# Two gated attention layers (sliding-window, then latent plus differential) with final norm

A Trainium2 kernel in Tile, and a series of changes to it. Each change is traced through the code, then its result is given.

The kernel takes 512 tokens of width 2048 through two layers, keeping activations as 16 transposed slices of 128 features. Each fp32 operand of a projection is split into an F32R high part, copied by ScalarE, and a low part, subtracted by VectorE, and each projection product is three matmuls added in one PSUM accumulation. `Weights` streams weight units a few slots ahead of the matmuls, while `Flow` keeps posted low halves, deferred steps and attention pieces and issues them between projection units. The waits between engines come from the accesses to each tile, and a tile slot is reused once all accessors of the earlier tile are done. `phase` additionally keeps the listed engines in code order: ACT, PE and DVE during the opening loop, and for most later phases ACT alone.

## The inputs

The reference program's inputs, by name, type and shape:

~~~text
x: float32 [1, 512, 2048]
rel_bias: float32 [32, 32]
swa_norm: float32 [1, 2048]
swa_w_in: float32 [1, 2048, 4608]
swa_q_gain: float32 [1, 64]
swa_k_gain: float32 [1, 64]
swa_sinks: float32 [1, 32]
swa_w_out: float32 [1, 2048, 2048]
rwkv_norm: float32 [0, 2048]
rwkv_mix: float32 [0, 6, 2048]
rwkv_w_in: float32 [0, 4, 2048, 2048]
rwkv_w0: float32 [0, 2048]
rwkv_w_lora1: float32 [0, 2048, 96]
rwkv_w_lora2: float32 [0, 96, 2048]
rwkv_a0: float32 [0, 2048]
rwkv_a_lora1: float32 [0, 2048, 96]
rwkv_a_lora2: float32 [0, 96, 2048]
rwkv_k_k: float32 [0, 2048]
rwkv_k_a: float32 [0, 2048]
rwkv_r_k: float32 [0, 32, 64]
rwkv_gn_w: float32 [0, 2048]
rwkv_gn_b: float32 [0, 2048]
rwkv_w_out: float32 [0, 2048, 2048]
mlstm_norm: float32 [0, 2048]
mlstm_w_in: float32 [0, 2048, 8208]
mlstm_b_i: float32 [0, 8]
mlstm_b_f: float32 [0, 8]
mlstm_h_gain: float32 [0, 8, 256]
mlstm_w_out: float32 [0, 2048, 2048]
fox_norm: float32 [0, 2048]
fox_w_in: float32 [0, 2048, 8224]
fox_b_f: float32 [0, 32]
fox_q_gain: float32 [0, 64]
fox_k_gain: float32 [0, 64]
fox_w_out: float32 [0, 2048, 2048]
meta_tokens_2: float32 [16, 2048]
attn_norm_w_2: float32 [1, 2048]
w_in_2: float32 [1, 2048, 5952]
diff_lambda_2: float32 [1, 4, 64]
diff_subln_w_2: float32 [1, 128]
mla_q_norm_w_2: float32 [1, 512]
w_uq_2: float32 [1, 512, 1536]
mla_kv_norm_w_2: float32 [1, 256]
w_ukv_2: float32 [1, 256, 2048]
w_out_2: float32 [1, 2048, 2048]
final_norm_w_2: float32 [2048]
~~~

## The kernel

This version passes the check below. Parts that the changes do not touch are left out, as marked.

~~~python
from contextlib import ExitStack
import math
import concourse.bass as bass
import concourse.tile as tile
from concourse import mybir
from concourse._compat import with_exitstack
from concourse.masks import make_identity
F32 = mybir.dt.float32
F32R = mybir.dt.float32r
ACTF = mybir.ActivationFunctionType
ALU = mybir.AluOpType
AX = mybir.AxisListType
PSUM = bass.MemoryType.PSUM
DRAM = bass.MemoryType.DRAM
D = 2048
KT = 16
S = 512
NTB = 4
META = 16
LK = S + META
HALF = LK // 2
EPS = 1e-6
BIG = 1e30
ZROW = 384
LAM0 = 0.8 - 0.6 * math.exp(0.0)
def f32(ap):
    return ap.bitcast(F32)
@with_exitstack
def mixer_kernel(ctx, tc, x, rel_bias, swa_norm, w_in1, q_gain, k_gain, sinks, w_out1,
# ... lines 30 to 32 left out
    class Pools:
        def __init__(self):
            self.open = {}
        def __call__(self, name, bufs=1, side=None, space=None):
            kw = dict(name=name, bufs=bufs)
            if side:
                kw["side"] = side
            if space is not None:
                kw["space"] = space
            else:
                kw["reuse_waits"] = "tile"
            cm = tc.tile_pool(**kw)
            p = cm.__enter__()
            self.open[name] = cm
            return p
        def close(self, *names):
            for n in names:
                self.open.pop(n).__exit__(None, None, None)
    in_order = []
    def phase(engines):
        while in_order:
            in_order.pop().__exit__(None, None, None)
        if engines:
            in_order.append(tc.manual_schedule(engines=engines))
            in_order[0].__enter__()
    ACT, DVE, PE = mybir.EngineType.Activation, mybir.EngineType.DVE, mybir.EngineType.PE
    phase({ACT, PE, DVE})
    P = Pools()
    dram = P("dram", space=DRAM)
    const = P("const", side="left")
# ... lines 63 to 66 left out
    def pj():
        return ps_pj.tile([128, 512], F32, tag="pj", name="pj")
    def tpt():
        return ps_tp.tile([128, 4, 128], F32, tag="tp", name="tp")
# ... lines 71 to 78 left out
    ot1_d = dram.tile([KT, 128, S], F32, name="ot1_d")
    ot2_d = dram.tile([KT, 128, S], F32, name="ot2_d")
    x1_d = dram.tile([S, D], F32, name="x1_d")
    bm_d = dram.tile([32, 128 * 385], F32, name="bm_d")
    rs_d = dram.tile([32, 128], F32, name="rs_d")
    def rsqrt_mean(o, ss, n, rows=128):
        w = ss.shape[1]
        nc.gpsimd.tensor_scalar(out=o, in0=ss, scalar1=1.0 / n, scalar2=EPS,
                                op0=ALU.mult, op1=ALU.add)
        nc.gpsimd.tensor_tensor(out=o, in0=o, in1=mhalf[:rows, :w], op=ALU.pow)
    def mm(o, l, r, start, stop):
        nc.tensor.matmul(o, lhsT=l, rhs=r, start=start, stop=stop)
    class Weights:
        def __init__(self):
            self.raws = []
            self.units = []
            self.nr = 0
            self.nu = 0
            self.nl = 0
            self.raw_t = {}
            self.pool, self.wb = wp, WB
            self.hl = {}
        def chunk(self, src, nk, kper, width, ndma=2):
            per = kper * ndma
            base = len(self.units)
            for r in range(0, nk, per):
                n = min(per, nk - r)
                self.raws.append((src, r, n, width))
                for i in range(r, r + n, kper):
                    m = min(kper, nk - i)
                    self.units.append((len(self.raws) - 1, (i - r) * width, m * width))
            return base, kper, width
        def load(self, r):
            src, k0, n, width = self.raws[r]
            raw = wp.tile([128, 1024], F32, tag="raw", name="raw", bufs=RAWB)
# ... lines 114 to 124 left out
        def high(self, u):
            while self.nu < len(self.units) and self.nu <= u:
                r, o, n = self.units[self.nu]
                while self.nr < len(self.raws) and self.nr <= r + RAWB - 2:
                    self.load(self.nr)
                    self.nr += 1
                h = self.pool.tile([128, 512], F32R, tag="wh", name="wh", bufs=self.wb)
                nc.scalar.activation(out=h[:, :n], in_=self.raw_t[r][:, o:o + n], func=ACTF.Copy)
                self.hl[self.nu] = [h, None]
                self.nu += 1
        def low(self, u):
            while self.nl < len(self.units) and self.nl <= u:
                self.high(self.nl)
                r, o, n = self.units[self.nl]
                h = self.hl[self.nl][0]
                l = self.pool.tile([128, 512], F32R, tag="wl", name="wl", bufs=self.wb)
                nc.vector.tensor_tensor(out=l[:, :n], in0=self.raw_t[r][:, o:o + n], in1=f32(h[:, :n]),
                                        op=ALU.subtract)
                self.hl[self.nl][1] = l
                self.nl += 1
        def get(self, ch, k, kmin=None):
            base, kper, width = ch
            u = base + k // kper
            lim = base + (k if kmin is None else kmin) // kper + self.wb - 1
            self.low(u)
            if self.nl < self.nu:
                self.low(min(self.nl, lim))
            else:
                self.high(min(self.nu, lim))
            h, l = self.hl[u]
            o = (k % kper) * width
            return h[:, o:o + width], l[:, o:o + width]
    RAWB, WB = 3, 4
    W = Weights()
    class Flow:
        def __init__(self):
            self.later = []
            self.posts = []
            self.extra = []
            self.done = set()
            self.credit = 0.0
            self.rate = 0.0
        def defer(self, n, fn):
            self.later.append([n, fn])
        def post(self, fn):
            self.posts.append(fn)
        def run_posts(self):
            while self.posts:
                self.posts.pop(0)()
# ... lines 174 to 182 left out
        def unit(self):
# ... lines 184 to 188 left out
            while self.credit >= 1.0 and self.extra:
# ... lines 190 to 192 left out
                self.credit -= 1.0
        def plan(self, need, units):
            n = 0
            for nd, fn in self.extra:
                if nd == need:
                    break
                n += 1
            self.rate = n / units
        def pump(self):
            need, fn = self.extra.pop(0)
            assert need is None or need in self.done, need
            self.run_posts()
            fn()
        def require(self, tag):
            while tag not in self.done:
                self.pump()
        def flush_later(self):
            while self.later:
                d = min(self.later, key=lambda d: d[0])
                self.later.remove(d)
                self.run_posts()
                d[1]()
            self.run_posts()
        def flush(self):
            self.flush_later()
            while self.extra:
                self.pump()
            self.flush_later()
    F = Flow()
    def split(h, l, src, scale=None):
        kw = {} if scale is None else {"scale": scale}
        nc.scalar.activation(out=h, in_=src, func=ACTF.Copy, **kw)
        def low():
            if scale is None:
                nc.vector.tensor_tensor(out=l, in0=src, in1=f32(h), op=ALU.subtract)
            else:
                nc.vector.scalar_tensor_tensor(
                    out=l, in0=src, scalar=scale, in1=f32(h), op0=ALU.mult, op1=ALU.subtract)
        F.post(low)
    def k_order(nk, nb):
        if nk < 6 or nb == 1:
            return [(k, b, k) for k in range(nk) for b in range(nb)]
        o = [(k, b) for b in range(nb) for k in (0, 1)]
# ... lines 236 to 248 left out
    def proj_t(ch, nk, items, keep=False):
        for k, b, km in k_order(nk, len(items)):
            cols, parts, evac = items[b]
            wh, wl = W.get(ch, k, 0 if keep else km)
            a, l = wh[:, cols], wl[:, cols]
            for o, rhs in parts:
                mm(o, a, rhs(k)[0], k == 0, False)
            for o, rhs in parts:
                mm(o, a, rhs(k)[1], False, False)
            for o, rhs in parts:
                mm(o, l, rhs(k)[0], False, k == nk - 1)
            if k == nk - 1:
                evac()
            F.unit()
# ... lines 263 to 293 left out
    identr = const.tile([128, 128], F32R, name="identr")
    ident = f32(identr)
    mhalf = const.tile([128, 8], F32, name="mhalf")
    ones2 = const.tile([128, 2], F32, name="ones2")
    gcols = const.tile([128, 39], F32, name="gcols")
    nsink = const.tile([128, 32], F32, name="nsink")
    gkq = const.tile([128, 64], F32, name="gkq")
    rb2 = const.tile([128, LK], F32, name="rb2")
    rstd1 = const.tile([128, NTB], F32, name="rstd1")
    rstd2 = const.tile([128, NTB], F32, name="rstd2")
    mrstd = const.tile([128, 1], F32, name="mrstd")
    nlam = const.tile([128, 1], F32, name="nlam")
    G1, G2, GQ, GKV, GSUB = 0, 16, 32, 36, 38
    xa = P("xa", side="left")
    xh1 = xa.tile([128, KT, S], F32R, tag="h", name="xh1")
    xl1 = xa.tile([128, KT, S], F32R, tag="l", name="xl1")
    bvec = rb2[:32, :384]
    xs = P("xs", side="right")
    def load_x(c, parts=1):
        t = xs.tile([128, NTB, 512], F32, tag="x", name="xcol", bufs=3)
        n = 512 // parts
        for i in range(parts):
            o = c * 512 + i * n
            nc.sync.dma_start(out=t[:, :, i * n:(i + 1) * n],
                              in_=x[:, o:o + n].rearrange("(t p) c -> p t c", p=128))
        return t
    grow = xs.tile([39, 128], F32, name="grow")
# ... lines 321 to 324 left out
    xc = [xs.tile([128, NTB, 512], F32, tag="x", name="xcol", bufs=3)]
# ... lines 326 to 330 left out
    warm = xs.tile([128, 1], F32, name="warm")
    nc.gpsimd.memset(warm, 0.0)
    nc.scalar.activation(out=warm, in_=warm, func=ACTF.Exp)
    eye = xs.tile([128, 128], F32, name="eye")
    make_identity(nc, eye)
    nc.vector.memset(mhalf, -0.5)
    nc.vector.memset(ones2, 1.0)
    nc.vector.tensor_copy(out=identr, in_=eye)
    kv_ps = [pj() for _ in range(NTB)]
    def warm_up(n):
        for i in range(n):
            nc.tensor.transpose(kv_ps[3][:, 0:128], ident, ident)
    warm_up(10)
    gps = tpt()
    nc.tensor.transpose(gps[:, 0, :16], grow[:16], ident[:16, :16])
    nc.vector.tensor_copy(out=gcols[:, 0:16], in_=gps[:, 0, :16])
    ss1 = xs.tile([128, NTB, 4], F32, name="ss1")
    def squares(xcol, c, ss, pool, t):
        junk = pool.tile([128, 512], F32, tag="junk", name="junk", bufs=1)
        nc.scalar.activation(out=junk, in_=xcol[:, t, :], func=ACTF.Square,
                             accum_out=ss[:, t, c:c + 1])
    def x_to_t(xcol, c, i, xh, xl, off, gbase, alt=False):
        k = 4 * c + i
        tp = ps_sc.tile([128, 4, 128], F32, tag="sc", name="xtp") if alt else tpt()
        for t in range(NTB):
            nc.tensor.transpose(tp[:, t, :], xcol[:, t, i * 128:(i + 1) * 128], ident)
        split(xh[:, k, off:off + S], xl[:, k, off:off + S],
              tp.rearrange("p t c -> p (t c)"), gcols[:, gbase + k:gbase + k + 1])
    def row_bcast(dst, col, n=128):
        o = ps_sc.tile([128, 512], F32, tag="sc", name="rbps")
        nc.tensor.matmul(o[:, :n], lhsT=col[:n].to_broadcast([n, 128]), rhs=ident[:n, :n],
                         start=True, stop=True)
        nc.scalar.activation(out=dst, in_=o[:, :n], func=ACTF.Copy)
    bd = bm_d[0:1, 0:1]
    def misc_a():
        for r, ap in ((16, attn_norm), (32, qnorm), (36, kvnorm), (38, subln)):
            load_g(r, ap)
        srow = xs.tile([128, 32], F32, name="srow")
        nc.sync.dma_start(out=srow, in_=sinks[0].partition_broadcast(128))
        gq_t = xs.tile([128, 64], F32, name="gq_t")
        gk_t = xs.tile([128, 64], F32, name="gk_t")
        nc.sync.dma_start(out=gq_t, in_=q_gain[0].partition_broadcast(128))
        nc.sync.dma_start(out=gk_t, in_=k_gain[0].partition_broadcast(128))
        relt = xs.tile([32, 32], F32, name="relt")
        hot = xs.tile([32, 384], F32, name="hot")
        outm = xs.tile([32, 384], F32, name="outm")
# ... lines 377 to 379 left out
        lrow = xs.tile([128, 256], F32, name="lrow")
# ... lines 381 to 387 left out
    def misc_c():
        gps = tpt()
        nc.tensor.transpose(gps[:, 0, :39], grow, ident[:39, :39])
        nc.vector.tensor_copy(out=gcols[:, 16:39], in_=gps[:, 0, 16:39])
    def misc_b(srow, gq_t, gk_t, relt, hot, outm, lrow):
        nc.vector.tensor_scalar(out=nsink, in0=srow, scalar1=-1.0, scalar2=None, op0=ALU.mult)
        nc.vector.scalar_tensor_tensor(out=gkq, in0=gq_t, scalar=-0.125, in1=gk_t,
                                       op0=ALU.mult, op1=ALU.mult)
        bps = ps_sc.tile([128, 512], F32, tag="sc", name="bps")
        nc.tensor.matmul(bps[:32, :384], lhsT=relt, rhs=hot, start=True, stop=True)
        nc.vector.scalar_tensor_tensor(out=bvec, in0=bps[:32, :384], scalar=-1.0, in1=outm,
                                       op0=ALU.mult, op1=ALU.add)
        spread(0)
        ljunk = xs.tile([128, 64], F32, name="ljunk")
        ldot = xs.tile([128, 2], F32, name="ldot")
        for i in range(2):
            nc.vector.tensor_tensor(out=ljunk, in0=lrow[:, i * 128:i * 128 + 64],
                                    in1=lrow[:, i * 128 + 64:i * 128 + 128], op=ALU.mult)
            nc.vector.tensor_reduce(out=ldot[:, i:i + 1], in_=ljunk, axis=AX.X, op=ALU.add)
        nc.scalar.activation(out=ldot, in_=ldot, func=ACTF.Exp)
        nc.vector.tensor_tensor(out=nlam, in0=ldot[:, 1:2], in1=ldot[:, 0:1], op=ALU.subtract)
        nc.vector.tensor_scalar(out=nlam, in0=nlam, scalar1=-LAM0, scalar2=None, op0=ALU.add)
    sq_done = set()
    for c in range(1, 3):
        xc.append(load_x(c))
    x_to_t(xc[0], 0, 0, xh1, xl1, 0, G1)
    W.high(0)
    warm_up(5)
    F.run_posts()
    W.low(0)
    x_to_t(xc[0], 0, 1, xh1, xl1, 0, G1, True)
    for k in range(KT):
        if k == 2:
            xc.append(load_x(3))
            mi = misc_a()
        if k == 10:
            misc_b(*mi)
        if k == 11:
            misc_c()
        F.run_posts()
        W.get(c_kv, k)
        wh, wl = W.get(c_kv, k)
        nx = k + 2
        if 2 < nx < KT:
            x_to_t(xc[nx // 4], nx // 4, nx % 4, xh1, xl1, 0, G1, nx % 2 == 1)
        if 0 < k < 12:
            for q in range(min(16, k * 4 // 3 + 2)):
                if q not in sq_done:
                    sq_done.add(q)
                    squares(xc[q // 4], q // 4, ss1, xs, q % 4)
        if k == 13:
            ssr = xs.tile([128, NTB], F32, name="ssr")
            nc.vector.tensor_reduce(out=ssr, in_=ss1, axis=AX.X, op=ALU.add)
            rsqrt_mean(rstd1, ssr, D)
        F.run_posts()
        for b in range(NTB):
            ah = xh1[:, k, b * 128:(b + 1) * 128]
            al = xl1[:, k, b * 128:(b + 1) * 128]
            mm(kv_ps[b], ah, wh, k == 0, False)
            mm(kv_ps[b], ah, wl, False, False)
            mm(kv_ps[b], al, wh, False, k == KT - 1)
            if k == 0 and b == 1:
                x_to_t(xc[0], 0, 2, xh1, xl1, 0, G1)
            if b % 2:
                W.get(c_kv, k)
    P.close("xs")
    phase({ACT})
    p1 = P("p1", side="right")
    kth = p1.tile([128, 4, S], F32R, name="kth")
    ktl = p1.tile([128, 4, S], F32R, name="ktl")
    vt = [p1.tile([128, 4, 2, 64], F32R, name=f"v{t}") for t in range(NTB)]
    def hstat():
        return p1.tile([128, 8], F32, tag="st", name="st", bufs=4)
    def qn_t():
        return p1.tile([128, 512], F32, tag="qn", name="qn", bufs=4)
    def qs_t():
        return p1.tile([128, 8, 2, 64], F32R, tag="qs", name="qs", bufs=4)
    kn_all = p1.tile([128, 4, 256], F32, tag="p", name="kn_all", bufs=2)
# ... lines 466 to 506 left out
    def swa_bias(g):
        for i in range(2):
            b = p1.tile([128, 4, 256], F32, tag="bias", name="bias", bufs=4)
# ... lines 510 to 515 left out
    def swa_q(g):
        ps = [pj() for _ in range(NTB)]
        def evac(t):
            qn = qn_t()
            nc.scalar.activation(out=qn, in_=ps[t], func=ACTF.Copy, scale=rstd1[:, t:t + 1])
            sq = p1.tile([128, 512], F32, tag="sq", name="sq", bufs=1)
# ... lines 522 to 527 left out
            def norm():
                qn3 = qn.rearrange("p (h d) -> p h d", h=8)
                nc.gpsimd.tensor_tensor(out=qn3, in0=qn3, in1=st.unsqueeze(2).to_broadcast([128, 8, 64]),
                                        op=ALU.mult)
                qs = qs_t()
                split(qs[:, :, 0, :], qs[:, :, 1, :], qn3)
                qt = p1.tile([128, 8, 128], F32R, tag="qt", name="qt", bufs=6)
                qts[g, t] = qt
                def tr(i):
                    tp = tpt()
                    for h in range(4):
                        nc.tensor.transpose(tp[:, h, :].bitcast(F32R),
                                            qs[:, 4 * i + h].rearrange("p a b -> p (a b)"), identr)
                    if i == 0:
                        nc.scalar.activation(out=qt[:, 4 * i:4 * i + 4, :], in_=tp, func=ACTF.Copy)
                    else:
                        nc.vector.tensor_copy(out=qt[:, 4:8, :], in_=tp)
                    if i == 1:
                        F.done.add(("q", g, t))
                F.defer(6, lambda: tr(0))
                F.defer(6 + 1, lambda: tr(1))
            F.defer(2, stat)
            F.defer(13 + 3 * t, norm)
        proj_n(c_q[g], KT, lambda k, b: (xh1[:, k, b * 128:(b + 1) * 128],
                                         xl1[:, k, b * 128:(b + 1) * 128]), ps, evac)
    def swa_pieces():
        items = [(g, t, i) for g in range(4) for t in range(NTB) for i in range(2)]
        st = {}
        def s1(n, j):
# ... lines 557 to 559 left out
            if j == 0:
                st[n] = dict(
                    p=p1.tile([128, 4, 256], F32, tag="p", name="p", bufs=2),
                    nm=p1.tile([128, 4], F32, tag="nm", name="nm", bufs=3),
                    sm=p1.tile([128, 4], F32, tag="sm", name="sm", bufs=3))
# ... lines 565 to 571 left out
            sc = ps_sc.tile([128, 2, 256], F32, tag="sc", name="sc")
# ... lines 573 to 584 left out
            if j == 1:
                es = p1.tile([128, 4], F32, tag="es", name="es", bufs=3)
                st[n]["es"] = es
                nc.vector.tensor_tensor(out=es, in0=nm, in1=nsink[:, h0:h0 + 4], op=ALU.subtract)
                nc.scalar.activation(out=es, in_=es, func=ACTF.Exp)
        def norm(n):
            g, t, i = items[n]
            w = 128 if t == 0 else 256
            p, es, sm = st[n]["p"], st[n]["es"], st[n]["sm"]
            nc.vector.tensor_tensor(out=es, in0=es, in1=sm, op=ALU.add)
            nc.vector.reciprocal(out=es, in_=es)
            for b in range(4):
                nc.vector.tensor_scalar(out=p[:, b, :w], in0=p[:, b, :w], scalar1=es[:, b:b + 1],
                                        scalar2=None, op0=ALU.mult)
        def s2(n, kb):
            g, t, i = items[n]
            if kb == 0:
                st[n]["pth"] = p1.tile([128, 2, 512], F32R, tag="pth", name="pth", bufs=1)
                st[n]["ptl"] = p1.tile([128, 2, 512], F32R, tag="ptl", name="ptl", bufs=1)
            tp = tpt()
            for b in range(4):
                nc.tensor.transpose(tp[:, b, :], st[n]["p"][:, b, kb * 128:(kb + 1) * 128], ident)
            split(st[n]["pth"][:, kb, :], st[n]["ptl"][:, kb, :], tp.rearrange("p a b -> p (a b)"))
        def s3(n):
            g, t, i = items[n]
# ... lines 610 to 613 left out
            o = ps_tp.tile([128, 512], F32, tag="tp", name="pv")
# ... lines 615 to 618 left out
            tmp = p1.tile([64, 4, 128], F32, tag="otmp", name="otmp", bufs=1)
            nc.scalar.activation(out=tmp.rearrange("p a b -> p (a b)"), in_=o[64:128, :], func=ACTF.Copy)
            ot = p1.tile([128, 2, 128], F32, tag="ot", name="ot", bufs=2)
# ... lines 622 to 633 left out
        N = len(items)
        for n in range(N + 2):
            cur = n < N
            need = ("q", items[n][0], items[n][1]) if cur else None
            prev = 1 <= n <= N
            def first(n=n, cur=cur, prev=prev):
                if cur:
                    s1(n, 0)
# ... lines 642 to 660 left out
    def gate_evac(ps, rb, o, c, h, l, pool, wait):
        gs = pool.tile([128, 512], F32, tag="gs", name="gs", bufs=4)
        th = pool.tile([128, 512], F32, tag="th", name="th", bufs=4)
        nc.vector.tensor_tensor(out=gs, in0=ps, in1=rb, op=ALU.mult)
        nc.scalar.activation(out=th, in_=gs, func=ACTF.Tanh, scale=0.5)
        def rest():
            nc.vector.scalar_tensor_tensor(out=gs, in0=th, scalar=1.0, in1=gs, op0=ALU.add, op1=ALU.mult)
            nc.vector.scalar_tensor_tensor(out=gs, in0=o, scalar=c, in1=gs, op0=ALU.mult, op1=ALU.mult)
            split(h, l, gs)
        F.defer(wait, rest)
    og = {}
    def gate1(c):
        ps = [pj() for _ in range(4)]
        def load():
            og["o"] = og["gp"].tile([128, 4, S], F32, tag="oin", name="oin", bufs=2)
            nc.sync.dma_start(out=og["o"], in_=ot1_d[4 * c:4 * c + 4].rearrange("k p c -> p k c"))
        def evac(m):
            if c == 0 and m == 0:
                F.flush()
                P.close("p1")
                og["p"] = P("og1", side="right")
                og["h"] = og["p"].tile([128, KT, S], F32R, name="ogh1")
                og["l"] = og["p"].tile([128, KT, S], F32R, name="ogl1")
                og["gp"] = P("gp1", side="right")
                load()
            k = 4 * c + m
            gate_evac(ps[m], rb2[:, :S], og["o"][:, m, :], 0.5, og["h"][:, k, :], og["l"][:, k, :], og["gp"],
                      9 if c == 0 else 4)
        if c:
            F.defer(20, load)
        proj_t(c_g1[c], KT, [(slice(m * 128, (m + 1) * 128),
                              [(ps[m], lambda k: (xh1[:, k, :], xl1[:, k, :]))],
                              lambda m=m: evac(m)) for m in range(4)])
    for t in range(NTB):
        F.defer(12 + t, lambda t=t: row_bcast(rb2[:, t * 128:(t + 1) * 128], rstd1[:, t:t + 1]))
    F.rate = 1.1
    phase({ACT})
    for c in range(4):
        gate1(c)
    P.close("xa")
    xb = P("xb", side="left")
    xh2 = xb.tile([128, KT, LK], F32R, tag="h", name="xh2")
    xl2 = xb.tile([128, KT, LK], F32R, tag="l", name="xl2")
    XR = {}
    def open_xr():
# ... lines 706 to 708 left out
        XR["ss"] = XR["p"].tile([128, NTB, 4], F32, name="ss2")
        XR[0] = load_r(0)
        meta_in()
    def load_r(c):
        xr = XR["p"].tile([128, NTB, 512], F32, tag="xr", name="xr", bufs=2)
        nc.sync.dma_start(out=xr, in_=x[:, c * 512:(c + 1) * 512].rearrange("(t p) c -> p t c", p=128))
        return xr
    def meta_in():
        xr_p = XR["p"]
        mt = xr_p.tile([16, D], F32, name="mt")
        nc.sync.dma_start(out=mt, in_=meta)
        mss = xr_p.tile([16, 1], F32, name="mss")
        mjunk = xr_p.tile([16, D], F32, name="mjunk")
        def rest():
            nc.scalar.activation(out=mjunk, in_=mt, func=ACTF.Square, accum_out=mss)
            rsqrt_mean(mrstd[:16], mss, D, rows=16)
            mps = ps_tp.tile([128, KT, 16], F32, tag="tp", name="mps")
            for k in range(KT):
                nc.tensor.transpose(mps[:, k, :], mt[:, k * 128:(k + 1) * 128], ident[:16, :16])
            mg = xr_p.tile([128, KT, 16], F32, name="mg")
# ... lines 729 to 734 left out
    def out1(c):
# ... lines 736 to 749 left out
        def finish():
            ssr2 = XR["p"].tile([128, NTB], F32, name="ssr2")
# ... lines 752 to 771 left out
    def open_b2():
        P.close("xr", "og1")
        ms = P("ms", side="left")
        B2["cqh"] = ms.tile([128, 4, S], F32R, name="cqh")
        B2["cql"] = ms.tile([128, 4, S], F32R, name="cql")
        CW = 2 * LK + 128
        B2["ckh"] = ms.tile([128, CW], F32R, name="ckh")
        B2["ckl"] = ms.tile([128, CW], F32R, name="ckl")
        B2["kph"] = ms.tile([128, LK], F32R, name="kph")
        B2["kpl"] = ms.tile([128, LK], F32R, name="kpl")
        B2["qpt"] = ms.tile([128, 8, S], F32R, name="qpt")
        p2c = P("p2c", side="right")
        lat = P("lat", side="right")
        for nm_, shape, src in (
# ... lines 786 to 789 left out
            t = (p2c if shape[1] == LK else lat).tile(shape, F32, name=nm_)
            nc.sync.dma_start(out=t, in_=src)
            B2[nm_] = t
        B2["rsub"] = p2c.tile([128, 32], F32, name="rsub")
        B2["p2c"] = p2c
        B2["lat"] = lat
    def small(name, n=4, bufs=4):
        return B2["p2c"].tile([128, n], F32, tag="sm_" + name, name=name, bufs=bufs)
    def wide():
        return B2["p2c"].tile([128, LK], F32, tag="wide", name="wide", bufs=2)
    phase({})
    cq_ps = [pj() for _ in range(NTB)]
    def cq_evac(t):
        if t == 0:
# ... lines 804 to 806 left out
            B2["cqn"] = B2["lat"].tile([128, NTB, 512], F32, name="cqn")
# ... lines 808 to 826 left out
    ck_m = ps_tp.tile([128, 512], F32, tag="tp", name="ck_m")
    def ck_evac(b):
        lat = B2["lat"]
        if b == 0:
            B2["ckn"] = lat.tile([128, NTB + 1, 256], F32, name="ckn")
            B2["krn"] = lat.tile([128, NTB + 1, 2, 64], F32R, name="krn")
            B2["krl"] = lat.tile([128, NTB + 1, 2, 64], F32R, name="krl")
# ... lines 834 to 840 left out
        kr = lat.tile([128, 192], F32, tag="kr", name="kr", bufs=2)
# ... lines 842 to 863 left out
    def ck_tr(k):
# ... lines 865 to 871 left out
        tp = ps_sc.tile([128, 512], F32, tag="sc", name="cktp")
# ... lines 873 to 881 left out
    def kp_tr(e):
        src, dst = ((B2["krn"], B2["kph"]), (B2["krl"], B2["kpl"]))[e]
        tp = tpt()
        for t in range(NTB):
            nc.tensor.transpose(tp[:, t, :].bitcast(F32R), src[:, t].rearrange("p a b -> p (a b)"), identr)
        nc.scalar.activation(out=dst[:, META:], in_=tp.rearrange("p a b -> p (a b)"), func=ACTF.Copy)
        tp = ps_sc.tile([128, 512], F32, tag="sc", name="kptp")
        nc.tensor.transpose(tp[:, :16].bitcast(F32R),
                            src[:16, 4].rearrange("p a b -> p (a b)"), identr[:16, :16])
        nc.vector.tensor_copy(out=dst[:, :META], in_=tp[:, :16])
    proj_n(c_ck, KT, tok_m, [p_[:, :320] for p_ in ck_ps + [ck_m]], ck_evac)
    pe_ps = [pj() for _ in range(NTB)]
    def pe_evac(t):
        lat = B2["lat"]
        qc = lat.tile([128, 512], F32, tag="qc", name="qc", bufs=2)
        nc.scalar.activation(out=qc, in_=pe_ps[t], func=ACTF.Copy)
        q3 = qc.rearrange("p (h d) -> p h d", h=8)
        co = B2["cosq"][:, t, :].unsqueeze(1).to_broadcast([128, 8, 32])
        si = B2["sinq"][:, t, :].unsqueeze(1).to_broadcast([128, 8, 32])
        ra = lat.tile([128, 8, 64], F32, tag="ra", name="ra", bufs=2)
        rbt = lat.tile([128, 8, 64], F32, tag="rbt", name="rbt", bufs=1)
        nc.vector.tensor_tensor(out=ra[:, :, 0:32], in0=q3[:, :, 0:32], in1=co, op=ALU.mult)
        nc.vector.tensor_tensor(out=rbt[:, :, 0:32], in0=q3[:, :, 32:64], in1=si, op=ALU.mult)
        nc.vector.tensor_tensor(out=ra[:, :, 32:64], in0=q3[:, :, 0:32], in1=si, op=ALU.mult)
        nc.vector.tensor_tensor(out=rbt[:, :, 32:64], in0=q3[:, :, 32:64], in1=co, op=ALU.mult)
        nc.vector.tensor_tensor(out=ra[:, :, 0:32], in0=ra[:, :, 0:32], in1=rbt[:, :, 0:32], op=ALU.subtract)
        nc.vector.tensor_tensor(out=ra[:, :, 32:64], in0=ra[:, :, 32:64], in1=rbt[:, :, 32:64], op=ALU.add)
        qs = lat.tile([128, 8, 2, 64], F32R, tag="qps", name="qps", bufs=4)
        def rest():
            split(qs[:, :, 0, :], qs[:, :, 1, :], ra)
            for i in range(2):
                def tr(i=i):
                    tp = tpt()
                    for h in range(4):
                        nc.tensor.transpose(tp[:, h, :].bitcast(F32R),
                                            qs[:, 4 * i + h].rearrange("p a b -> p (a b)"), identr)
                    dst = B2["qpt"][:, 4 * i:4 * i + 4, t * 128:(t + 1) * 128]
                    if i == 0:
                        nc.scalar.activation(out=dst, in_=tp, func=ACTF.Copy)
                    else:
                        nc.vector.tensor_copy(out=dst, in_=tp)
                F.defer(5 + i, tr)
        F.defer(2 + 0 * t, rest)
    proj_n(c_pe, 4, lambda k, b: (B2["cqh"][:, k, b * 128:(b + 1) * 128],
                                  B2["cql"][:, k, b * 128:(b + 1) * 128]), pe_ps, pe_evac)
    def open_p2():
# ... lines 928 to 930 left out
        B2["edge"] = [B2["p2"].tile([128, 64], F32, name=f"edge{i}") for i in range(2)]
        for t in B2["edge"]:
            nc.gpsimd.memset(t, 0.0)
    def halves(src):
        return [lambda k: src(k, slice(0, HALF)), lambda k: src(k, slice(HALF, LK))]
    def xk(k, c):
        return xh2[:, k, c], xl2[:, k, c]
# ... lines 938 to 941 left out
    def mla_proj(h):
        p2 = B2["p2"]
        if h:
            F.require(("s1", "m", h - 1))
        qh = p2.tile([128, S], F32R, tag="mqh", name="mqh", bufs=1)
        ql = p2.tile([128, S], F32R, tag="mql", name="mql", bufs=1)
        kh = p2.tile([128, LK], F32R, tag="mkh", name="mkh", bufs=1)
        kl = p2.tile([128, LK], F32R, tag="mkl", name="mkl", bufs=1)
        cq_, ckv = c_m[h]
        pq = pj()
        proj_t(cq_, 4, [(slice(0, 128), [(pq, lambda k: (B2["cqh"][:, k, :], B2["cql"][:, k, :]))],
                         lambda: split(qh, ql, pq))])
        pk = [pj(), pj()]
        hv = halves(ckx)
        def kev():
            for i in range(2):
                c = slice(i * HALF, (i + 1) * HALF)
                split(kh[:, c], kl[:, c], pk[i][:, :HALF], -1.0)
        proj_t(ckv, 2, [(slice(0, 128), [(pk[i][:, :HALF], hv[i]) for i in range(2)], kev)], keep=h % 2 == 0)
        if h % 2 == 0:
            if h:
                F.require(("s3", "m", h - 1))
            vh = p2.tile([128, 5, 2, 128], F32R, tag="mvh", name="mvh", bufs=1)
            vl = p2.tile([128, 5, 2, 128], F32R, tag="mvl", name="mvl", bufs=1)
            heads["v"] = (vh, vl)
            for b0 in (0, 2, 4):
                pv = pj()
                nb = min(2, 5 - b0)
                for b in range(b0, b0 + nb):
                    o = pv[:, (b - b0) * 256:(b - b0 + 1) * 256].rearrange("p (a c) -> p a c", a=2)
                    for k in range(2):
                        wh, wl = W.get(ckv, k, 0)
                        wh = wh.rearrange("p (a c) -> p a c", a=2)[:, :, 128:]
                        wl = wl.rearrange("p (a c) -> p a c", a=2)[:, :, 128:]
                        if b < 4:
                            ah, al = ckx(k, slice(b * 128, (b + 1) * 128))
                        else:
                            c = slice(2 * LK + 64 * k, 2 * LK + 64 * k + 64)
                            ah, al = B2["ckh"][:, c], B2["ckl"][:, c]
                            o = o[:64]
                        mm(o, ah, wh, k == 0, False)
                        mm(o, ah, wl, False, False)
                        mm(o, al, wh, False, k == 1)
                    F.unit()
                n = 128 if b0 < 4 else 64
                split(vh[:n, b0:b0 + nb].rearrange("p a b c -> p (a b c)"),
                      vl[:n, b0:b0 + nb].rearrange("p a b c -> p (a b c)"), pv[:n, :nb * 256])
        vh, vl = heads["v"]
        heads["m", h] = (qh, ql, kh, kl, vh[:, :, h % 2, :], vl[:, :, h % 2, :])
        F.done.add(("m", h))
    def diff_qk(h):
        half = [slice(0, 64), slice(64, 128)]
        pq = pj()
        pk = [pj(), pj()]
        hv = halves(xk)
        def qev():
            if h:
                F.require(("s1", "d", h - 1))
            p2 = B2["p2"]
            qd = [p2.tile([128, S], F32R, tag=f"dq{i}", name=f"dq{i}", bufs=1) for i in range(2)]
            ql = p2.tile([128, S], F32R, tag="dql", name="dql", bufs=1)
            ks = [p2.tile([128, LK], F32R, tag=f"dk{i}", name=f"dk{i}", bufs=1) for i in range(2)]
            heads["d", h] = (qd, ql, ks, None)
            t = wide()
            nc.vector.scalar_tensor_tensor(out=t[:, :S], in0=pq, scalar=-0.125 * 2.0 ** (h + 1),
                                           in1=rb2[:, META:], op0=ALU.mult, op1=ALU.mult)
            for i in range(2):
                split(qd[i][half[i]], ql[half[i]], t[half[i], :S])
            for i in range(2):
                nc.scalar.activation(out=qd[i][half[1 - i]], in_=t[half[i], :S], func=ACTF.Copy)
        def kev():
            ks = heads["d", h][2]
            t = wide()
            for i in range(2):
                c = slice(i * HALF, (i + 1) * HALF)
                nc.vector.tensor_tensor(out=t[:, c], in0=pk[i][:, :HALF], in1=rb2[:, c], op=ALU.mult)
            for i in range(2):
                split(ks[i][half[i]], ks[i][half[1 - i]], t[half[i]])
        proj_t(c_dqk[h], KT, [
            (slice(0, 128), [(pq, lambda k: xk(k, slice(META, LK)))], qev),
            (slice(128, 256), [(pk[i][:, :HALF], hv[i]) for i in range(2)], kev)])
    def diff_v(h):
        p2 = B2["p2"]
        pk = [pj(), pj()]
        hv = halves(xk)
        def ev():
            t = wide()
            for i in range(2):
                c = slice(i * HALF, (i + 1) * HALF)
                nc.vector.tensor_tensor(out=t[:, c], in0=pk[i][:, :HALF], in1=rb2[:, c], op=ALU.mult)
            if h:
                F.require(("s3", "d", h - 1))
            vh = p2.tile([128, 5, 128], F32R, tag="dvh", name="dvh", bufs=1)
            vl = p2.tile([128, 5, 128], F32R, tag="dvl", name="dvl", bufs=1)
            heads["d", h] += (vh, vl)
            def tr():
                tp = tpt()
                for b in range(4):
                    nc.tensor.transpose(tp[:, b, :], t[:, b * 128:(b + 1) * 128], ident)
                split(vh[:, 0:4].rearrange("p a b -> p (a b)"), vl[:, 0:4].rearrange("p a b -> p (a b)"),
                      tp.rearrange("p a b -> p (a b)"))
            def tr2():
                tp = tpt()
                nc.tensor.transpose(tp[:64, 0, :], te, ident)
                split(vh[:64, 4], vl[:64, 4], tp[:64, 0, :])
                F.done.add(("d", h))
            F.defer(2, tr)
            F.defer(3, tr2)
            te = p2.tile([128, 64], F32, tag="te", name="te", bufs=1)
            F.post(lambda: nc.vector.tensor_copy(
                out=te.rearrange("p (j c) -> p j c", j=4), in_=edge(t)))
        proj_t(c_dv[h], KT, [(slice(0, 128), [(pk[i][:, :HALF], hv[i]) for i in range(2)], ev)])
    CSC = 192 ** -0.5
    PTW = ZROW * 3 + S
    def col(kb, q):
        return kb * ZROW + q
    def attn_pieces():
# ... lines 1059 to 1061 left out
        def s1(n, comp):
# ... lines 1063 to 1073 left out
            p = p2.tile([128, LK], F32, tag="p", name="p2t", bufs=4)
            m = nm[:, comp:comp + 1]
            for pi, (a, b) in enumerate(parts):
                sc = ps_sc.tile([128, 512], F32, tag="sc", name="sc2")
# ... lines 1078 to 1111 left out
        def s2(n):
            kind, h, j = items[n]
            if j == 0:
                p2 = B2["p2"]
                st[kind, h] = dict(
                    pth=p2.tile([128, PTW], F32R, tag="pth", name="pth2", bufs=1),
                    ptl=p2.tile([128, PTW], F32R, tag="ptl", name="ptl2", bufs=1),
                    pbh=p2.tile([64, 4, 16], F32R, tag="pbh", name="pbh", bufs=1),
                    pbl=p2.tile([64, 4, 16], F32R, tag="pbl", name="pbl", bufs=1))
# ... lines 1121 to 1149 left out
        def s3(kind, h, part):
# ... lines 1151 to 1153 left out
            if part == 0:
                hd["o"] = ps_tp.tile([128, 512], F32, tag="tp", name="pv2")
# ... lines 1156 to 1171 left out
            if kind == "d":
                sq = B2["p2"].tile([128, LK], F32, tag="p", name="sq2", bufs=4)
# ... lines 1174 to 1176 left out
        def s4(h):
            sq = st["d", h]["sq"]
            sp = ps_sc.tile([128, 512], F32, tag="sc", name="sqs")
# ... lines 1180 to 1188 left out
        N = len(items)
        for n in range(N + 3):
# ... lines 1191 to 1193 left out
            older = items[n - 3] if n >= 3 else None
            def first(n=n, cur=cur, prev=prev):
                if cur:
                    s1(n, 0)
# ... lines 1198 to 1213 left out
        return out_p
    phase({ACT})
    F.feed(attn_pieces())
    F.rate = 0.0
# ... lines 1218 to 1220 left out
    for h in range(8):
        F.plan(("d", h), 15)
        diff_v(h)
        if h < 7:
            F.plan(("m", h + 1), 40 + 3 * (h % 2))
            mla_proj(h + 1)
            diff_qk(h + 1)
    G = {}
    def sub_rows():
        tp = tpt()
        nc.tensor.transpose(tp[:32, 0, :], B2["rsub"], ident)
        rsr = const.tile([32, 128], F32, name="rsr")
        nc.vector.tensor_copy(out=rsr, in_=tp[:32, 0, :])
        nc.sync.dma_start(out=rs_d, in_=rsr)
    def gate2(c):
        ps = [pj() for _ in range(4)]
        def load():
            gp = G["gp"]
            r0 = (4 * c + 8) % 16
            G["o"] = gp.tile([128, 4, S], F32, tag="oin", name="oin2", bufs=2)
            nc.sync.dma_start(out=G["o"], in_=ot2_d[r0:r0 + 4].rearrange("k p c -> p k c"))
            if c >= 2:
                G["r"] = gp.tile([128, 4, S], F32, tag="rsb", name="rsb", bufs=1)
# ... lines 1244 to 1250 left out
        def evac(m):
            if c == 0 and m == 0:
# ... lines 1253 to 1256 left out
                G["h"] = ogp.tile([128, KT, S], F32R, name="ogh2")
                G["l"] = ogp.tile([128, KT, S], F32R, name="ogl2")
                G["sw"] = ogp.tile([128, 1], F32, name="sw")
# ... lines 1260 to 1267 left out
        if c:
            F.defer(20, load)
        proj_t(c_g2[c], KT, [(slice(m * 128, (m + 1) * 128),
                              [(ps[m], lambda k: xk(k, slice(META, LK)))],
                              lambda m=m: evac(m)) for m in range(4)])
    F.plan(("end",), 55)
    phase({ACT})
    for c in range(4):
        gate2(c)
    P.close("xb")
    fin = P("fin", side="left")
    hf = fin.tile([128, NTB, D], F32, name="hf")
    fb = fin.tile([128, D], F32, name="fb")
    ss3 = fin.tile([128, NTB, 5], F32, name="ss3")
    sr3 = fin.tile([128, NTB], F32, name="sr3")
    nc.sync.dma_start(out=fb, in_=fnorm.partition_broadcast(128))
    def open_ring():
        F.flush_later()
        P.close("gp2")
        W.pool, W.wb = P("wr", side="right"), KT
    def out2(c):
        cs = slice(c * 512, (c + 1) * 512)
        def evac(t, o, a, b):
            d = hf[:, t, a:b]
            nc.vector.tensor_tensor(out=d, in0=o, in1=d, op=ALU.add)
            junk = fin.tile([128, 512], F32, tag="junk", name="junk", bufs=2)
            i = c if b - a == 512 else 3 + (a - 1536) // 256
            nc.scalar.activation(out=junk[:, :b - a], in_=d, func=ACTF.Square, accum_out=ss3[:, t, i:i + 1])
            if b == D:
                last(t, 4 if b - a == 512 else 5)
            nc.vector.tensor_tensor(out=d, in0=d, in1=fb[:, a:b], op=ALU.mult)
        def last(t, n):
            s1 = sr3[:, t:t + 1]
            nc.vector.tensor_reduce(out=s1, in_=ss3[:, t, :n], axis=AX.X, op=ALU.add)
            rsqrt_mean(s1, s1, D)
            F.defer(2, lambda: scale(t, s1))
        def scale(t, s1):
            n = 4 if t < NTB - 1 else 2
            for q in range(4):
                d = hf[:, t, q * 512:(q + 1) * 512]
                if q % 2:
                    nc.scalar.activation(out=d, in_=d, func=ACTF.Copy, scale=s1)
                else:
                    nc.vector.tensor_scalar(out=d, in0=d, scalar1=s1, scalar2=None, op0=ALU.mult)
                if (q + 1) % n == 0:
                    cs = slice((q + 1 - n) * 512, (q + 1) * 512)
                    nc.sync.dma_start(out=out[t * 128:(t + 1) * 128, cs], in_=hf[:, t, cs])
        def part(o, k, t, km, a, b):
            wh, wl = W.get(c_o2[c][k // 8], k % 8, km - k // 8 * 8)
            wh, wl = wh[:, a:b], wl[:, a:b]
            r = slice(t * 128, (t + 1) * 128)
            ah, al = G["h"][:, k, r], G["l"][:, k, r]
            mm(o, ah, wh, k == 0, False)
            mm(o, ah, wl, False, False)
            mm(o, al, wh, False, k == KT - 1)
            if k == KT - 1:
                evac(t, o, c * 512 + a, c * 512 + b)
            F.unit()
# ... lines 1326 to 1362 left out
_INS = ["x", "rel_bias", "swa_norm", "swa_w_in", "swa_q_gain", "swa_k_gain", "swa_sinks", "swa_w_out",
        "meta_tokens_2", "attn_norm_w_2", "w_in_2", "diff_lambda_2", "diff_subln_w_2",
        "mla_q_norm_w_2", "w_uq_2", "mla_kv_norm_w_2", "w_ukv_2", "w_out_2", "final_norm_w_2"]
def kernel(**inputs):
# ... lines 1367 to 1374 left out
    for name, a in pairs:
        arrays[f"in_{name}_dram"] = a
        args.append(nc.dram_tensor(f"in_{name}_dram", a.shape, _mybir.dt.from_np(a.dtype), kind="ExternalInput").ap())
    args.append(nc.dram_tensor("out_0_dram", (1, 512, 2048), _mybir.dt.float32, kind="ExternalOutput").ap())
# ... lines 1379 to 1383 left out
~~~

## The check

Each version is built for the chip and then run in the instruction-level simulator with its race detector on. The run must end, and the outputs must be finite and agree with the reference within bounds. A version can fail by a data race (a PSUM bank conflict among them), a semaphore race, a deadlock, NaN or inf, wrong values, a read of memory that it has not written, or a refusal by the build. The simulator fills memory that was never written with NaN and refuses most reads of bytes that still belong to an earlier tile. Tile gives a tile its slot at its first write; tiles of one tag take their slots in the order in which the code first writes them, while other ready work may be reordered; a deadlock over slots is found when the kernel is built.

## Change 1, to the kernel above

This one passes the check and is taken as given; a later change starts from it.

~~~diff
--- before.py
+++ after.py
@@ -23,6 +23,7 @@
 BIG = 1e30
 ZROW = 384
 LAM0 = 0.8 - 0.6 * math.exp(0.0)
+RATE_V, RATE_QK, RATE_G = 0.7, 0.55, 0.5
 def f32(ap):
     return ap.bitcast(F32)
 @with_exitstack
@@ -56,7 +57,8 @@
             in_order.append(tc.manual_schedule(engines=engines))
             in_order[0].__enter__()
     ACT, DVE, PE = mybir.EngineType.Activation, mybir.EngineType.DVE, mybir.EngineType.PE
-    phase({ACT, PE, DVE})
+    POOL, SP = mybir.EngineType.Pool, mybir.EngineType.SP
+    phase({ACT,PE,DVE})
     P = Pools()
     dram = P("dram", space=DRAM)
     const = P("const", side="left")
@@ -81,6 +83,14 @@
     x1_d = dram.tile([S, D], F32, name="x1_d")
     bm_d = dram.tile([32, 128 * 385], F32, name="bm_d")
     rs_d = dram.tile([32, 128], F32, name="rs_d")
+    def split(h, l, src, scale=None):
+        kw = {} if scale is None else {"scale": scale}
+        nc.scalar.activation(out=h, in_=src, func=ACTF.Copy, **kw)
+        if scale is None:
+            nc.vector.tensor_tensor(out=l, in0=src, in1=f32(h), op=ALU.subtract)
+        else:
+            nc.vector.scalar_tensor_tensor(
+                out=l, in0=src, scalar=scale, in1=f32(h), op0=ALU.mult, op1=ALU.subtract)
     def rsqrt_mean(o, ss, n, rows=128):
         w = ss.shape[1]
         nc.gpsimd.tensor_scalar(out=o, in0=ss, scalar1=1.0 / n, scalar2=EPS,
@@ -95,6 +105,8 @@
             self.nr = 0
             self.nu = 0
             self.nl = 0
+            self.cur = -1
+            self.step = 0
             self.raw_t = {}
             self.pool, self.wb = wp, WB
             self.hl = {}
@@ -154,12 +166,13 @@
             h, l = self.hl[u]
             o = (k % kper) * width
             return h[:, o:o + width], l[:, o:o + width]
-    RAWB, WB = 3, 4
+    RAWB, WB, LA = 3, 4, 2
     W = Weights()
     class Flow:
         def __init__(self):
             self.later = []
             self.posts = []
+            self.pumped = 0
             self.extra = []
             self.done = set()
             self.credit = 0.0
@@ -206,6 +219,7 @@
         def require(self, tag):
             while tag not in self.done:
                 self.pump()
+                self.pumped += 1
         def flush_later(self):
             while self.later:
                 d = min(self.later, key=lambda d: d[0])
@@ -219,7 +233,7 @@
                 self.pump()
             self.flush_later()
     F = Flow()
-    def split(h, l, src, scale=None):
+    def split(h, l, src, scale=None, src_l=None):
         kw = {} if scale is None else {"scale": scale}
         nc.scalar.activation(out=h, in_=src, func=ACTF.Copy, **kw)
         def low():
@@ -538,7 +552,7 @@
                     for h in range(4):
                         nc.tensor.transpose(tp[:, h, :].bitcast(F32R),
                                             qs[:, 4 * i + h].rearrange("p a b -> p (a b)"), identr)
-                    if i == 0:
+                    if i == 0 or 0:
                         nc.scalar.activation(out=qt[:, 4 * i:4 * i + 4, :], in_=tp, func=ACTF.Copy)
                     else:
                         nc.vector.tensor_copy(out=qt[:, 4:8, :], in_=tp)
@@ -594,8 +608,12 @@
             nc.vector.tensor_tensor(out=es, in0=es, in1=sm, op=ALU.add)
             nc.vector.reciprocal(out=es, in_=es)
             for b in range(4):
-                nc.vector.tensor_scalar(out=p[:, b, :w], in0=p[:, b, :w], scalar1=es[:, b:b + 1],
-                                        scalar2=None, op0=ALU.mult)
+                if b < 4 - 0:
+                    (nc.gpsimd if b < 0 else nc.vector).tensor_scalar(out=p[:, b, :w], in0=p[:, b, :w], scalar1=es[:, b:b + 1],
+                                            scalar2=None, op0=ALU.mult)
+                else:
+                    nc.scalar.activation(out=p[:, b, :w], in_=p[:, b, :w], func=ACTF.Copy,
+                                         scale=es[:, b:b + 1])
         def s2(n, kb):
             g, t, i = items[n]
             if kb == 0:
@@ -893,6 +911,7 @@
     pe_ps = [pj() for _ in range(NTB)]
     def pe_evac(t):
         lat = B2["lat"]
+        rope_e = nc.gpsimd if t in (-1,) else nc.vector
         qc = lat.tile([128, 512], F32, tag="qc", name="qc", bufs=2)
         nc.scalar.activation(out=qc, in_=pe_ps[t], func=ACTF.Copy)
         q3 = qc.rearrange("p (h d) -> p h d", h=8)
@@ -900,12 +919,12 @@
         si = B2["sinq"][:, t, :].unsqueeze(1).to_broadcast([128, 8, 32])
         ra = lat.tile([128, 8, 64], F32, tag="ra", name="ra", bufs=2)
         rbt = lat.tile([128, 8, 64], F32, tag="rbt", name="rbt", bufs=1)
-        nc.vector.tensor_tensor(out=ra[:, :, 0:32], in0=q3[:, :, 0:32], in1=co, op=ALU.mult)
-        nc.vector.tensor_tensor(out=rbt[:, :, 0:32], in0=q3[:, :, 32:64], in1=si, op=ALU.mult)
-        nc.vector.tensor_tensor(out=ra[:, :, 32:64], in0=q3[:, :, 0:32], in1=si, op=ALU.mult)
-        nc.vector.tensor_tensor(out=rbt[:, :, 32:64], in0=q3[:, :, 32:64], in1=co, op=ALU.mult)
-        nc.vector.tensor_tensor(out=ra[:, :, 0:32], in0=ra[:, :, 0:32], in1=rbt[:, :, 0:32], op=ALU.subtract)
-        nc.vector.tensor_tensor(out=ra[:, :, 32:64], in0=ra[:, :, 32:64], in1=rbt[:, :, 32:64], op=ALU.add)
+        rope_e.tensor_tensor(out=ra[:, :, 0:32], in0=q3[:, :, 0:32], in1=co, op=ALU.mult)
+        rope_e.tensor_tensor(out=rbt[:, :, 0:32], in0=q3[:, :, 32:64], in1=si, op=ALU.mult)
+        rope_e.tensor_tensor(out=ra[:, :, 32:64], in0=q3[:, :, 0:32], in1=si, op=ALU.mult)
+        rope_e.tensor_tensor(out=rbt[:, :, 32:64], in0=q3[:, :, 32:64], in1=co, op=ALU.mult)
+        rope_e.tensor_tensor(out=ra[:, :, 0:32], in0=ra[:, :, 0:32], in1=rbt[:, :, 0:32], op=ALU.subtract)
+        rope_e.tensor_tensor(out=ra[:, :, 32:64], in0=ra[:, :, 32:64], in1=rbt[:, :, 32:64], op=ALU.add)
         qs = lat.tile([128, 8, 2, 64], F32R, tag="qps", name="qps", bufs=4)
         def rest():
             split(qs[:, :, 0, :], qs[:, :, 1, :], ra)
~~~

## Change 2, on top of change 1

~~~diff
--- before.py
+++ after.py
@@ -350,11 +350,11 @@
     nc.vector.memset(mhalf, -0.5)
     nc.vector.memset(ones2, 1.0)
     nc.vector.tensor_copy(out=identr, in_=eye)
-    kv_ps = [pj() for _ in range(NTB)]
+    warm_ps = pj().rearrange("p (a b) -> p a b", b=128)
     def warm_up(n):
         for i in range(n):
-            nc.tensor.transpose(kv_ps[3][:, 0:128], ident, ident)
-    warm_up(10)
+            nc.tensor.transpose(warm_ps[:, i % 4, :], ident, ident)
+    warm_up(14)
     gps = tpt()
     nc.tensor.transpose(gps[:, 0, :16], grow[:16], ident[:16, :16])
     nc.vector.tensor_copy(out=gcols[:, 0:16], in_=gps[:, 0, :16])
@@ -375,6 +375,7 @@
         nc.tensor.matmul(o[:, :n], lhsT=col[:n].to_broadcast([n, 128]), rhs=ident[:n, :n],
                          start=True, stop=True)
         nc.scalar.activation(out=dst, in_=o[:, :n], func=ACTF.Copy)
+    kv_ps = [pj() for _ in range(NTB)]
     bd = bm_d[0:1, 0:1]
     def misc_a():
         for r, ap in ((16, attn_norm), (32, qnorm), (36, kvnorm), (38, subln)):
@@ -425,11 +426,8 @@
     for c in range(1, 3):
         xc.append(load_x(c))
     x_to_t(xc[0], 0, 0, xh1, xl1, 0, G1)
-    W.high(0)
-    warm_up(5)
+    x_to_t(xc[0], 0, 1, xh1, xl1, 0, G1, True)
     F.run_posts()
-    W.low(0)
-    x_to_t(xc[0], 0, 1, xh1, xl1, 0, G1, True)
     for k in range(KT):
         if k == 2:
             xc.append(load_x(3))
@@ -438,15 +436,14 @@
             misc_b(*mi)
         if k == 11:
             misc_c()
-        F.run_posts()
         W.get(c_kv, k)
         wh, wl = W.get(c_kv, k)
         nx = k + 2
-        if 2 < nx < KT:
+        if nx < KT:
             x_to_t(xc[nx // 4], nx // 4, nx % 4, xh1, xl1, 0, G1, nx % 2 == 1)
-        if 0 < k < 12:
-            for q in range(min(16, k * 4 // 3 + 2)):
-                if q not in sq_done:
+        if k < 12:
+            for q in ((k * 4) // 3, (k * 4) // 3 + 1):
+                if q < 16 and q not in sq_done:
                     sq_done.add(q)
                     squares(xc[q // 4], q // 4, ss1, xs, q % 4)
         if k == 13:
@@ -460,8 +457,6 @@
             mm(kv_ps[b], ah, wh, k == 0, False)
             mm(kv_ps[b], ah, wl, False, False)
             mm(kv_ps[b], al, wh, False, k == KT - 1)
-            if k == 0 and b == 1:
-                x_to_t(xc[0], 0, 2, xh1, xl1, 0, G1)
             if b % 2:
                 W.get(c_kv, k)
     P.close("xs")
@@ -703,7 +698,7 @@
                 load()
             k = 4 * c + m
             gate_evac(ps[m], rb2[:, :S], og["o"][:, m, :], 0.5, og["h"][:, k, :], og["l"][:, k, :], og["gp"],
-                      9 if c == 0 else 4)
+                      7 if c == 0 else 4)
         if c:
             F.defer(20, load)
         proj_t(c_g1[c], KT, [(slice(m * 128, (m + 1) * 128),
@@ -1241,7 +1236,7 @@
         F.plan(("d", h), 15)
         diff_v(h)
         if h < 7:
-            F.plan(("m", h + 1), 40 + 3 * (h % 2))
+            F.plan(("m", h + 1), 34 + 4 + 2 + 3 * (h % 2))
             mla_proj(h + 1)
             diff_qk(h + 1)
     G = {}
@@ -1289,7 +1284,7 @@
         proj_t(c_g2[c], KT, [(slice(m * 128, (m + 1) * 128),
                               [(ps[m], lambda k: xk(k, slice(META, LK)))],
                               lambda m=m: evac(m)) for m in range(4)])
-    F.plan(("end",), 55)
+    F.plan(None if False else ('end',), 60)
     phase({ACT})
     for c in range(4):
         gate2(c)
@@ -1321,16 +1316,14 @@
             rsqrt_mean(s1, s1, D)
             F.defer(2, lambda: scale(t, s1))
         def scale(t, s1):
-            n = 4 if t < NTB - 1 else 2
             for q in range(4):
                 d = hf[:, t, q * 512:(q + 1) * 512]
                 if q % 2:
                     nc.scalar.activation(out=d, in_=d, func=ACTF.Copy, scale=s1)
+                    nc.sync.dma_start(out=out[t * 128:(t + 1) * 128, (q - 1) * 512:(q + 1) * 512],
+                                      in_=hf[:, t, (q - 1) * 512:(q + 1) * 512])
                 else:
                     nc.vector.tensor_scalar(out=d, in0=d, scalar1=s1, scalar2=None, op0=ALU.mult)
-                if (q + 1) % n == 0:
-                    cs = slice((q + 1 - n) * 512, (q + 1) * 512)
-                    nc.sync.dma_start(out=out[t * 128:(t + 1) * 128, cs], in_=hf[:, t, cs])
         def part(o, k, t, km, a, b):
             wh, wl = W.get(c_o2[c][k // 8], k % 8, km - k // 8 * 8)
             wh, wl = wh[:, a:b], wl[:, a:b]
~~~

The change gives the warm-up transposes their own `warm_ps`, reorders the opening transposes, posts and squares, retunes two pacing numbers, and stores `out` in column pairs. Two things are to be checked: whether `warm_ps` gives up its `pj` slot before a `kv_ps` tile must be written there, and whether the new `q` ranges write all of `ss1` before `tensor_reduce` reads it at `k == 13`.

`warm_ps` is one `pj` tile whose accessors are 14 `nc.tensor.transpose` calls that read only `ident`, all issued ahead of the loop. The `kv_ps` tiles are first written by the `k == 0` matmuls, on the same engine, which `phase({ACT,PE,DVE})` keeps in code order. The Trainium skill's page "TensorE: Matmul & The Clock Gate" says that a transpose is a matmul and that matmuls complete in program order. The release of `warm_ps` therefore depends on nothing behind a `kv_ps` write, and the start flag at `k == 0` overwrites what the transposes left.

The pairs `(k * 4) // 3` and `(k * 4) // 3 + 1` now begin at `k == 0`. For `k` from 0 to 11 they are 0,1; 1,2; 2,3; 4,5; 5,6; 6,7; 8,9; 9,10; 10,11; 12,13; 13,14; 14,15. Every `q` from 0 to 15 occurs, and each writes its own element of `ss1`. `q == 12` comes at `k == 9`, after `xc[3]` is appended at `k == 2`. The `tensor_reduce` at `k == 13` follows all sixteen writes. The one `F.run_posts()` left in each trip issues the post of that trip's `x_to_t` before the trip's matmuls, so no later transpose waits for an unissued reader.

Verdict: it passes the check.

Result: the version passed the check.

## Change 3, on top of change 2

~~~diff
--- before.py
+++ after.py
@@ -426,8 +426,10 @@
     for c in range(1, 3):
         xc.append(load_x(c))
     x_to_t(xc[0], 0, 0, xh1, xl1, 0, G1)
+    W.high(0)
+    F.run_posts()
+    W.low(0)
     x_to_t(xc[0], 0, 1, xh1, xl1, 0, G1, True)
-    F.run_posts()
     for k in range(KT):
         if k == 2:
             xc.append(load_x(3))
@@ -436,12 +438,13 @@
             misc_b(*mi)
         if k == 11:
             misc_c()
+        F.run_posts()
         W.get(c_kv, k)
         wh, wl = W.get(c_kv, k)
         nx = k + 2
-        if nx < KT:
+        if 2 < nx < KT:
             x_to_t(xc[nx // 4], nx // 4, nx % 4, xh1, xl1, 0, G1, nx % 2 == 1)
-        if k < 12:
+        if 0 < k < 12:
             for q in ((k * 4) // 3, (k * 4) // 3 + 1):
                 if q < 16 and q not in sq_done:
                     sq_done.add(q)
@@ -457,6 +460,8 @@
             mm(kv_ps[b], ah, wh, k == 0, False)
             mm(kv_ps[b], ah, wl, False, False)
             mm(kv_ps[b], al, wh, False, k == KT - 1)
+            if k == 0 and b == 1:
+                x_to_t(xc[0], 0, 2, xh1, xl1, 0, G1)
             if b % 2:
                 W.get(c_kv, k)
     P.close("xs")
@@ -1316,14 +1321,16 @@
             rsqrt_mean(s1, s1, D)
             F.defer(2, lambda: scale(t, s1))
         def scale(t, s1):
+            n = 4 if t < NTB - 1 else 2
             for q in range(4):
                 d = hf[:, t, q * 512:(q + 1) * 512]
                 if q % 2:
                     nc.scalar.activation(out=d, in_=d, func=ACTF.Copy, scale=s1)
-                    nc.sync.dma_start(out=out[t * 128:(t + 1) * 128, (q - 1) * 512:(q + 1) * 512],
-                                      in_=hf[:, t, (q - 1) * 512:(q + 1) * 512])
                 else:
                     nc.vector.tensor_scalar(out=d, in0=d, scalar1=s1, scalar2=None, op0=ALU.mult)
+                if (q + 1) % n == 0:
+                    cs = slice((q + 1 - n) * 512, (q + 1) * 512)
+                    nc.sync.dma_start(out=out[t * 128:(t + 1) * 128, cs], in_=hf[:, t, cs])
         def part(o, k, t, km, a, b):
             wh, wl = W.get(c_o2[c][k // 8], k % 8, km - k // 8 * 8)
             wh, wl = wh[:, a:b], wl[:, a:b]
~~~

The change issues weight unit 0 earlier, moves the third `x_to_t` between the first matmuls, starts the `squares` loop at `k == 1`, and restores the `n`-block stores of `out`. Two things are to be checked: whether the `q` pairs reached write every column of `ss1` before `tensor_reduce` reads it, and whether the post left by the third `x_to_t` runs before `xl1[:, 2]` is read.

`ss1` is `[128, NTB, 4]`, 16 elements per partition, and `squares(xc[q // 4], q // 4, ss1, xs, q % 4)` writes one of them through `accum_out=ss[:, t, c:c + 1]`. The condition is now `if 0 < k < 12`, while `q` still takes only `(k * 4) // 3` and `(k * 4) // 3 + 1`. `k == 1` gives 1 and 2, `k == 2` gives 2 and 3, and the pairs rise to 14 and 15 at `k == 11`. Only `k == 0` yields `q == 0`, and that trip is excluded. Fifteen elements are written, and `ss1[:, 0, 0:1]` is not.

The third `x_to_t` leaves its post at `k == 0`, `b == 1`. The first `F.run_posts()` of `k == 1` issues it, and slice 2 is read at `k == 2`, so `xl1[:, 2]` is in order.

At `k == 13` `nc.vector.tensor_reduce(out=ssr, in_=ss1, axis=AX.X, op=ALU.add)` reads all 16 elements, including the one never written. A chip would add leftover bytes there and spoil `rstd1[:, 0:1]`, so the fault is real.

Verdict: it reads memory that it has not written, or goes out of bounds.

Result: the version read memory that it had not written, or went out of bounds.

~~~text
RuntimeError: Attempt to read data for sbuf tensor ss1_137 (id: 25) accessed memory that's partially uninitialized
~~~

## Change 4, on top of change 2

~~~diff
--- before.py
+++ after.py
@@ -354,7 +354,7 @@
     def warm_up(n):
         for i in range(n):
             nc.tensor.transpose(warm_ps[:, i % 4, :], ident, ident)
-    warm_up(14)
+    warm_up(12)
     gps = tpt()
     nc.tensor.transpose(gps[:, 0, :16], grow[:16], ident[:16, :16])
     nc.vector.tensor_copy(out=gcols[:, 0:16], in_=gps[:, 0, :16])
@@ -426,8 +426,10 @@
     for c in range(1, 3):
         xc.append(load_x(c))
     x_to_t(xc[0], 0, 0, xh1, xl1, 0, G1)
+    W.high(0)
+    F.run_posts()
+    W.low(0)
     x_to_t(xc[0], 0, 1, xh1, xl1, 0, G1, True)
-    F.run_posts()
     for k in range(KT):
         if k == 2:
             xc.append(load_x(3))
@@ -436,12 +438,13 @@
             misc_b(*mi)
         if k == 11:
             misc_c()
+        F.run_posts()
         W.get(c_kv, k)
         wh, wl = W.get(c_kv, k)
         nx = k + 2
-        if nx < KT:
+        if 2 < nx < KT:
             x_to_t(xc[nx // 4], nx // 4, nx % 4, xh1, xl1, 0, G1, nx % 2 == 1)
-        if k < 12:
+        if 0 < k < 12:
             for q in ((k * 4) // 3, (k * 4) // 3 + 1):
                 if q < 16 and q not in sq_done:
                     sq_done.add(q)
@@ -457,6 +460,8 @@
             mm(kv_ps[b], ah, wh, k == 0, False)
             mm(kv_ps[b], ah, wl, False, False)
             mm(kv_ps[b], al, wh, False, k == KT - 1)
+            if k == 0 and b == 1:
+                x_to_t(xc[0], 0, 2, xh1, xl1, 0, G1)
             if b % 2:
                 W.get(c_kv, k)
     P.close("xs")
@@ -698,7 +703,7 @@
                 load()
             k = 4 * c + m
             gate_evac(ps[m], rb2[:, :S], og["o"][:, m, :], 0.5, og["h"][:, k, :], og["l"][:, k, :], og["gp"],
-                      7 if c == 0 else 4)
+                      9 if c == 0 else 4)
         if c:
             F.defer(20, load)
         proj_t(c_g1[c], KT, [(slice(m * 128, (m + 1) * 128),
@@ -1236,7 +1241,7 @@
         F.plan(("d", h), 15)
         diff_v(h)
         if h < 7:
-            F.plan(("m", h + 1), 34 + 4 + 2 + 3 * (h % 2))
+            F.plan(("m", h + 1), 40 + 3 * (h % 2))
             mla_proj(h + 1)
             diff_qk(h + 1)
     G = {}
~~~

The change shortens the warm-up, issues weight unit 0 earlier, moves the third `x_to_t` between the first matmuls, starts `squares` at `k == 1`, and resets the `gate_evac` wait to 9. Two things are to be checked: whether `kv_ps` can take the `pj` slot of `warm_ps` when its matmuls need it, and whether every `q` from 0 to 15 reaches `squares` before `ss1` is reduced.

`warm_ps` is accessed by 12 transposes that read only `ident`, and all of them stand ahead of the loop on PE. `phase({ACT,PE,DVE})` keeps PE in code order, and the Trainium skill's page "TensorE: Matmul & The Clock Gate" says that matmuls, a transpose being one, complete in program order. The first `kv_ps` writes are the `k == 0` matmuls, behind those transposes, so the `pj` slot of `warm_ps` is freed by work that waits for none of them.

`squares` is called under `if 0 < k < 12` for `(k * 4) // 3` and `(k * 4) // 3 + 1` only. The pairs are 1,2 at `k == 1`, then 2,3; 4,5; 5,6; 6,7; 8,9; 9,10; 10,11; 12,13; 13,14; and 14,15 at `k == 11`. The value 0 belongs to `k == 0` alone, so `squares(xc[0], 0, ss1, xs, 0)` is never issued.

That call is the one that fills `ss1[:, 0, 0:1]`. At `k == 13` the `tensor_reduce` into `ssr` takes the whole of `ss1`, 16 elements per partition with 15 written. It reads the missing element, and on a chip the stale value would enter `rstd1` for the first 128 tokens.

Verdict: it reads memory that it has not written, or goes out of bounds.

Result: the version read memory that it had not written, or went out of bounds.

~~~text
RuntimeError: Attempt to read data for sbuf tensor ss1_135 (id: 25) accessed memory that's partially uninitialized
~~~
